# A change to a kernel

A Trainium2 kernel in raw Bass. Each change is traced through the code before it is run; then its result is given, and at the end why.

## The inputs

From the reference program:

~~~python
D_MODEL = 1024
BATCH = 1
SEQ = 1024
DEPTH = 1
CHUNK = 64
Q_BLOCK = 128
D_MIX = D_MODEL
GLA_WIDTH = D_MIX // 2
GLA_HEADS = 4
GLA_DV = GLA_WIDTH // GLA_HEADS
GLA_DK = GLA_DV // 2
GLA_LOWRANK = 16
GLA_TAU = 16.0
DIFF_WIDTH = D_MIX - GLA_WIDTH
DIFF_HEADS = 4
DIFF_DV = DIFF_WIDTH // DIFF_HEADS
DIFF_DQK = DIFF_DV // 2
ROPE_DIM = DIFF_DQK // 4
ROPE_THETA = 500000.0
MEM_LEN = 256
CROSS_HEADS = 4
CROSS_DH = D_MODEL // CROSS_HEADS
EPS = 1e-6
GLA_QK = GLA_HEADS * GLA_DK
DIFF_QK = DIFF_HEADS * 2 * DIFF_DQK
IN_SPLITS = (GLA_QK, GLA_QK, GLA_WIDTH, GLA_WIDTH, GLA_LOWRANK,
             DIFF_QK, DIFF_QK, DIFF_WIDTH, DIFF_WIDTH)
D_IN = 2 * GLA_QK + 2 * GLA_WIDTH + GLA_LOWRANK + 2 * DIFF_QK + 2 * DIFF_WIDTH
kernel_name = "hybrid_gla_diffattn_parallel_heads"
_drawn_inputs = setup_inputs
def setup_inputs(seed: int = 0) -> dict:
    key = jax.random.key(seed)
    ks = jax.random.split(key, 24)
    f32 = jnp.float32
    nrm = lambda k, shape, scale: jax.random.normal(k, shape, f32) * scale
    x = jax.random.normal(ks[0], (BATCH, SEQ, D_MODEL), f32)
    mem = jax.random.normal(ks[1], (BATCH, MEM_LEN, D_MODEL), f32)
    start = jax.random.randint(ks[2], (BATCH, 1), 0, 1024, dtype=jnp.int32)
    positions = (start + jnp.arange(SEQ, dtype=jnp.int32)[None, :]).astype(jnp.int32)
    return {
        "x": x,
        "mem": mem,
        "positions": positions,
        "norm_mix_w": 1.0 + nrm(ks[3], (DEPTH, D_MODEL), 0.02),
        "w_in": nrm(ks[4], (DEPTH, D_MODEL, D_IN), D_MODEL ** -0.5),
        "w_alpha2": nrm(ks[5], (DEPTH, GLA_LOWRANK, GLA_QK), GLA_LOWRANK ** -0.5),
        "b_alpha2": nrm(ks[6], (DEPTH, GLA_QK), 0.1),
        "gla_norm_w": 1.0 + nrm(ks[7], (DEPTH, GLA_DV), 0.02),
        "lam_q1": nrm(ks[8], (DEPTH, DIFF_DQK), 0.1),
        "lam_k1": nrm(ks[9], (DEPTH, DIFF_DQK), 0.1),
        "lam_q2": nrm(ks[10], (DEPTH, DIFF_DQK), 0.1),
        "lam_k2": nrm(ks[11], (DEPTH, DIFF_DQK), 0.1),
        "diff_norm_w": 1.0 + nrm(ks[12], (DEPTH, DIFF_DV), 0.02),
        "w_out": nrm(ks[13], (DEPTH, D_MIX, D_MODEL), D_MIX ** -0.5),
        "norm_cross_w": 1.0 + nrm(ks[14], (DEPTH, D_MODEL), 0.02),
        "norm_mem_w": 1.0 + nrm(ks[15], (DEPTH, D_MODEL), 0.02),
        "w_cq": nrm(ks[16], (DEPTH, D_MODEL, D_MODEL), D_MODEL ** -0.5),
        "w_ckv": nrm(ks[17], (DEPTH, D_MODEL, 2 * D_MODEL), D_MODEL ** -0.5),
        "w_co": nrm(ks[18], (DEPTH, D_MODEL, D_MODEL), D_MODEL ** -0.5),
        "final_norm_w": 1.0 + nrm(ks[19], (D_MODEL,), 0.02),
    }
def setup_inputs(seed=0):
    import zlib
    import numpy as np
    out = dict(_drawn_inputs(seed))
    spreads = {}
    factors = {'norm_mix_w': 3.011,
     'b_alpha2': 3.294,
     'gla_norm_w': 7.163,
     'lam_k1': 8.0,
     'lam_q2': 8.0,
     'diff_norm_w': 8.0,
     'norm_cross_w': 8.0,
     'norm_mem_w': 8.0,
     'final_norm_w': 2.838}
    for name, (base, spread) in spreads.items():
        noise = np.random.default_rng([zlib.crc32(name.encode()), seed]).standard_normal(out[name].shape)
        drawn = base * np.exp(spread * noise) if base else spread * noise
        out[name] = __import__('jax').numpy.asarray(drawn.astype(out[name].dtype))
    for name, factor in factors.items():
        out[name] = (out[name] * factor).astype(out[name].dtype)
    return out
~~~

## The kernel

This version passes the check below. Parts that the changes do not touch are left out, as marked.

~~~python
import math
from contextlib import ExitStack
import numpy as np
from concourse import mybir
F32 = mybir.dt.float32
F32R = mybir.dt.float32r
BF16 = mybir.dt.bfloat16
I32 = mybir.dt.int32
U32 = mybir.dt.uint32
ALU = mybir.AluOpType
ACT = mybir.ActivationFunctionType
AX = mybir.AxisListType
P = 128
S, D, M = 1024, 1024, 256
TT, KT, MT = S // P, D // P, M // P
EPS = 1e-6
CH = 64
GH, GDK, GDV, RANK = 4, 64, 128, 16
DH_N, DQK, DV = 4, 64, 128
XH, XD = 4, 256
ROPE, THETA = 16, 500000.0
LAM_INIT = 0.8 - 0.6 * math.exp(0.0)
NPAIR = GH // 2
NCH = S // CH
GLA_STEPS, DIFF_STEPS = NPAIR * TT, DH_N * TT
NEG = -1e30
C_GQ, C_GK, C_GV, C_GG, C_GA, C_DQ = 0, 256, 512, 1024, 1536, 1552
WC = 512
NW = 13
NRAW = 4
NSTAGE = 4
NV = 11
GROUPS = [("gqk",)] + [("gla", p) for p in range(NPAIR)] + [("diff", h) for h in range(DH_N)]
GROUPS += [("ck", 0), ("ck", 1), ("cv", 0), ("cv", 1), ("out", 0), ("out", 1)]
GROUPS += [("cq", 0), ("cq", 1), ("cq", 0), ("co", 0), ("co", 1), ("cq", 1), ("co", 0), ("co", 1)]
def group_stages():
    use = [[("G0", n, k) for n in range(2) for k in range(KT)]]
    use += [[("proj", p * TT + t) for t in range(TT)] for p in range(NPAIR)]
    use += [[("proj", GLA_STEPS + h * TT + t) for t in range(TT)] for h in range(DH_N)]
    use += [[("K", 4 * g + c) for c in range(4)] for g in range(2)]
    use += [[("V", g, m) for m in range(MT)] for g in range(2)]
    use += [[("X", g, t) for t in range(TT)] for g in range(2)]
    asked = [[[("Q", half, 2 * g + c // 2, c % 2) for c in range(4)] for g in range(2)] for half in range(2)]
    mapped = [[[("C", half, g, t) for t in range(TT // 2)] for g in range(2)] for half in range(2)]
    return use + [*asked[0], asked[1][0], *mapped[0], asked[1][1], *mapped[1]]
def stages():
    def tr(t):
        return [("tr", t, 0), ("tr", t, 1)]
# ... lines 49 to 70 left out
    def turned_maps(i):
        return [("T", i, g) for g in range(i % TT // 4 + 1)]
    last = DIFF_STEPS - 1
# ... lines 74 to 87 left out
    plan.extend([("K", 1), ("pvvar", last - 1), *turned_maps(last), ("pvfin", last - 1), ("K", 2), ("PV", last)])
# ... lines 89 to 104 left out
    def query(u, d):
        return ("Q", u // XH, u % XH, d)
    def split(u, d):
        return ("Qe", u // XH, u % XH, d)
    def head(kind, u):
        return (kind, u // XH, u % XH)
    def turned(u):
        return [(*head("PT", u), m) for m in range(MT)]
    def mixed_values(u):
        return [(*head("O", u), d) for d in range(2)]
    def attend(u):
        plan.extend([query(u + 1, 0), head("SC", u)] + (turned(u - 1) if u % XH else []))
        plan.extend([split(u + 1, 0), head("soft", u), query(u + 1, 1), split(u + 1, 1)])
        plan.extend(mixed_values(u - 1) if u % XH else [])
# ... lines 119 to 121 left out
    last = XH - 1
# ... lines 123 to 132 left out
    last = 2 * XH - 1
# ... lines 134 to 140 left out
    use = group_stages()
    place = {stage: n for n, stage in enumerate(plan)}
    def behind(stage):
        n = place[stage]
        if stage[0] == "proj" and stage[1] > GLA_STEPS:
            while plan[n][0] != "E":
                n += 1
        elif stage[0] == "proj":
            ends = ("o",)
            while n + 1 < len(plan) and not (plan[n][0] in ends and plan[n + 1][0] not in ends):
                n += 1
        elif stage[0] == "Q":
            n = place[("Qe", *stage[1:])]
        return plan[n]
    after = {}
    for g in range(2, len(use)):
        before = use[g - 1]
# ... lines 158 to 168 left out
    for stage in plan:
# ... lines 170 to 174 left out
PLAN = with_weights(stages())
SEEN = {}
NTH = {}
# ... lines 178 to 180 left out
def at(kind, *which):
    return NTH[(kind, *which)]
def rings(kinds):
    out = {}
    for stage in PLAN:
        if stage[0] in kinds:
            out[stage] = len(out)
    return out
TR = rings({"T", "MT", "HT", "PT"})
PJ = rings({"K", "V", "X", "Q", "O", "C"})
PJ_BANKS = (0, 2, 3, 1)
GROUP_OF = {stage: g for g, use in enumerate(group_stages()) for stage in use}
FIRST_USE = {use[0] for use in group_stages()} | {("Ca", 1, 0, 0)}
LAST_USE = {use[-1] for use in group_stages()}
SPLIT = rings({"Ke", "V", "Qe", "O"})
def late_banks():
    bank = {stage: PJ_BANKS[n % 4] for stage, n in PJ.items()}
    a, b, c, d = (PJ_BANKS[(PJ[("Q", 1, XH - 1, 0)] + n) % 4] for n in range(4))
    bank[("C", 1, 0, 0)], bank[("C", 1, 0, 1)], bank[("C", 1, 0, 2)] = a, 4, 5
    for h in (XH - 2, XH - 1):
        bank[("O", 1, h, 0)], bank[("O", 1, h, 1)] = ((b, c), (d, b))[h - XH + 2]
    later = [("C", 1, 0, 3)] + [("C", 1, 1, t) for t in range(4)]
    for stage, n in zip(later, (c, d, b, a, 4)):
        bank[stage] = n
    before, held = {}, {}
    for stage in PLAN:
        if stage[0] == "Ca":
            stage = ("C", *stage[1:])
        if stage in PJ and stage not in before:
            before[stage] = held.get(bank[stage])
            held[bank[stage]] = stage
    return bank, before
LATE_BANK, LATE_BEFORE = late_banks()
def new_states(s):
    n = 2 * (s % TT) + 1
    return [n, n + 1] if n + 1 < NCH else [n]
def state_no(s, n):
    return s // TT * (NCH - 1) + n
def wait(eng, sem, value):
    if value > 0:
        eng.wait_ge(sem, value)
def build(nc, a, out):
    with ExitStack() as ctx:
        def sb(name, shape, dt=F32, stack=ctx):
            return stack.enter_context(nc.sbuf_tensor(name, shape, dt))
        def sem(name):
            return ctx.enter_context(nc.semaphore(name))
        bank0 = ctx.enter_context(nc.psum_tensor("bank0", [P, 512], F32))
        bank1 = ctx.enter_context(nc.psum_tensor("bank1", [P, 512], F32))
        wide = ctx.enter_context(nc.psum_tensor("banks2to5", [P, 4, 512], F32))
        last2 = ctx.enter_context(nc.psum_tensor("banks6to7", [P, 2, 512], F32))
        banks = [bank0[:, :], bank1[:, :]] + [wide[:, j, :] for j in range(4)] + [last2[:, j, :] for j in range(2)]
# ... lines 233 to 237 left out
        ident = sb("ident", [P, P])
# ... lines 239 to 285 left out
        qkT_hi = sb("qkT_hi", [P, 2, S], F32R, part1)
        qkT_lo = sb("qkT_lo", [P, 2, S], F32R, part1)
# ... lines 288 to 320 left out
        v2 = sb("v2", [P, 2, 2, 256], F32R, zone_b)
# ... lines 322 to 341 left out
        mixed = nc.dram_tensor("mixed", (S, D), F32, kind="Internal").ap()
# ... lines 343 to 361 left out
        w_act, w_dve, w_used = sem("w_hi_ready"), sem("w_lo_ready"), sem("w_used")
# ... lines 363 to 366 left out
        g0_pe, g0_dve = sem("gqk_pe"), sem("gqk_done")
        prep_dve = sem("gla_zeros")
        qk_act, qk_dve = sem("gla_qk_hi"), sem("gla_qk_lo")
        kd_pe, kd_act, kd_dve = sem("kendT_pe"), sem("kendT_hi"), sem("kendT_lo")
        pj_pe, pj_act, pj_dve = sem("proj_pe"), sem("proj_act"), sem("proj_dve")
        sc_pe, sc_cp, sc_act, sc_dve = sem("gla_scores_pe"), sem("gla_masked"), sem("gla_scores_hi"), sem("gla_scores_lo")
        kv_pe, st_dve, st_act, stl_dve = sem("gla_kv_pe"), sem("state_ready"), sem("state_hi"), sem("state_lo")
        o_pe, o_sum, o_act, o_dve, o_pool, of_dve = (sem(n) for n in (
            "gla_out_pe", "gla_out_summed", "gla_out_squares", "gla_out_var", "gla_out_rsqrt", "gla_out_done"))
        ring_pe, ring_act, ring_dve = sem("turned_pe"), sem("turned_hi"), sem("turned_lo")
        tq_pe, tq_act, tq_dve = sem("diff_qkT_pe"), sem("diff_qkT_hi"), sem("diff_qkT_lo")
        s_pe, s_max, s_act, s_dve = sem("scores_pe"), sem("scores_max"), sem("scores_exp"), sem("maps_combined")
        pv_pe, pv_sum, pv_act, pv_dve, pv_pool, pf_dve = (sem(n) for n in (
            "pv_pe", "pv_summed", "pv_squares", "pv_var", "pv_rsqrt", "pv_done"))
        pr_pe, pr_act, pr_dve = sem("late_proj_pe"), sem("late_proj_hi"), sem("late_proj_done")
# ... lines 382 to 407 left out
        def cols(t, n=1):
            return slice(t * P, (t + n) * P)
        def input_dest(t, kk):
            hi, lo, c = (actT_hi, actT_lo, cols(t)) if t < TT else (memT_hi, memT_lo, cols(t - TT))
            return hi[:, 4 * kk:4 * kk + 4, c], lo[:, 4 * kk:4 * kk + 4, c]
        def ring_job(stage):
            kind, *w = stage
            ps = banks[6 + TR[stage] % 2]
            if kind == "T":
                i, g = w
                n = min(4, i % TT + 1 - 4 * g)
                ps = ps[:, 0:n * P].rearrange("p (j c) -> p j c", j=n)
                return prT_hi[:, 4 * g:4 * g + n, :], prT_lo[:, 4 * g:4 * g + n, :], ps
            if kind == "PT":
                return cpT_hi[:, w[2], :], cpT_lo[:, w[2], :], ps
            t, kk = w
            c = cols(t if kind == "MT" else t % 4)
            return (actT_hi[:, 4 * kk:4 * kk + 4, c], actT_lo[:, 4 * kk:4 * kk + 4, c],
                    ps.rearrange("p (j c) -> p j c", j=4))
        def query_keys(i):
            c = cols(i % TT)
            return qkT_hi[:, :, c], qkT_lo[:, :, c], bank1[:, 0:256].rearrange("p (j c) -> p j c", j=2)
        def late_job(stage):
            kind, *w = stage
            ps = banks[LATE_BANK[stage]]
            if kind == "K":
                return ck_hi[:, w[0], :], ck_lo[:, w[0], :], ps[:, 0:M], None
            if kind == "V":
                c = slice(WC * w[0], WC * w[0] + WC)
                return cv_hi[:, w[1], c], cv_lo[:, w[1], c], ps, None
            if kind == "Q":
                return cq_hi[:, w[2], :], cq_lo[:, w[2], :], ps, XD ** -0.5
            d = 2 * w[1] + w[2]
            return actT_hi[:, d, 512:1024], actT_lo[:, d, 512:1024], ps, None
        block = ctx.enter_context(nc.Block())
        @block.sync
        def _(sp):
            def load_input(t):
                src = a["x"][0, cols(t), :] if t < TT else a["mem"][0, cols(t - TT), :]
                sp.dma_start(stage_in[:, t % NSTAGE, :], src).then_inc(d_stage[t % NSTAGE], 16)
            def load_weight(n):
                if n < len(GROUPS) * KT:
                    src, _ = weight_tile(n)
                    dst = w_raw[:, n % NRAW, :]
                    if len(src.shape) == 3:
                        dst = dst.rearrange("p (j c) -> p j c", j=src.shape[1])
                    sp.dma_start(dst, src).then_inc(d_raw[n % NRAW], 16)
            load_input(0)
            load_input(1)
# ... lines 457 to 478 left out
            for stage in PLAN:
# ... lines 480 to 496 left out
                elif kind == "pvfin":
                    i = w[0]
                    h, t = divmod(i, TT)
                    sp.wait_ge(pf_dve, at("pvfin", i))
                    sp.dma_start(mixed[cols(t), GH * GDV + P * h:GH * GDV + P * h + P],
                                 mix_out[:, P * (i % 4):P * (i % 4) + P]).then_inc(d_mixd[i % 4], 16)
                elif kind == "loadm":
                    t = w[0]
                    if t == 0:
                        for j in range(2):
                            sp.wait_ge(d_mixg[j], 16 * GLA_STEPS // 2)
                        for j in range(4):
                            sp.wait_ge(d_mixd[j], 16 * DIFF_STEPS // 4)
                    else:
                        if t >= 2:
                            sp.wait_ge(ring_pe, TR[("MT", t - 2, 1)] + 1)
                    sp.dma_start((tile_a, tile_b)[t % 2][:, :], mixed[cols(t), :]).then_inc(d_tile[t % 2], 16)
                elif kind == "loadx":
                    if w[0] == 0:
                        sp.wait_ge(pr_pe, PJ[("V", 1, MT - 1)] + 1)
                    sp.dma_start(x_res[:, w[0], :], a["x"][0, cols(w[0]), :]).then_inc(d_xres[w[0]], 16)
                elif kind == "loadw":
                    sp.wait_ge(ring_pe, TR[("MT", TT - 1, 1)] + 1)
                    sp.dma_start(tile_b[:, :], a["final_norm_w"].partition_broadcast(P)).then_inc(d_fw, 16)
                elif kind == "fin":
                    sp.wait_ge(fo_dve, at("fin", w[0]))
                    sp.dma_start(out[0, cols(w[0]), :], x_res[:, w[0], :]).then_inc(d_out, 16)
            sp.wait_ge(d_out, 16 * TT)
        @block.gpsimd
        def _(pool):
            pool.memset(ident[:, :], 0.0).then_inc(pool_c, 1)
            pool.memset(gla_mask[:, :], 1.0).then_inc(pool_c, 1)
            pool.memset(neg_half[:, :], -0.5).then_inc(pool_c, 1)
            pool.wait_ge(pool_c, 3)
            pool.affine_select(out=ident[:, :], in_=ident[:, :], compare_op=ALU.not_equal, fill=1.0,
                               base=0, pattern=[[-1, P]], channel_multiplier=1).then_inc(pool_c, 1)
            pool.affine_select(out=gla_mask[:, :], in_=gla_mask[:, :], compare_op=ALU.is_ge, fill=0.0,
                               base=0, pattern=[[1, P]], channel_multiplier=-1).then_inc(pool_c, 1)
            pool.wait_ge(pool_c, 5)
            pool.memset(gla_mask[0:CH, CH:P], 0.0).then_inc(pool_c, 1)
            def rsqrt(dst, src, n, sem_in, value, sem_out):
                pool.wait_ge(sem_in, value)
                pool.tensor_tensor(dst, src, neg_half[:, 0:n], ALU.pow).then_inc(sem_out, 1)
            for stage in PLAN:
                kind, *w = stage
                if kind == "sq":
                    c = slice(w[0], w[0] + 1)
                    rsqrt(rs_in[:, c], var_in[:, c], 1, var_ok, at("sq", w[0]), rs_ok)
                elif kind == "o":
                    j = w[0] % 2
                    rsqrt(rs_o[:, j, :], var_o[:, j, :], 2, o_dve, at("o", w[0]), o_pool)
                elif kind == "PV":
                    j = w[0] % 2
                    rsqrt(rs_o[:, j, 0:1], var_o[:, j, 0:1], 1, pv_dve, at("PV", w[0]), pv_pool)
                elif kind == "nsq":
                    c = slice(w[0], w[0] + 1)
                    rsqrt(rs_x[:, c], var_x[:, c], 1, n_dve, at("nsq", w[0]), n_pool)
                elif kind == "fin":
                    c = slice(TT + w[0], TT + w[0] + 1)
                    rsqrt(rs_x[:, c], var_x[:, c], 1, f_dve, at("fin", w[0]), f_pool)
        @block.scalar
        def _(act):
            steps = [0]
            def then_wait(ins):
                steps[0] += 1
                ins.then_inc(act_step, 1)
                act.wait_ge(act_step, steps[0])
            squared = []
            def square(src, total, sem_done, value):
                if squared:
                    act.wait_ge(*squared.pop())
                n = src.shape[-1]
                act.activation(junk[:, 0:n], src, ACT.Square, accum_out=total).then_inc(sem_done, 1)
                squared.append((sem_done, value))
            def copy(dst, src, scale=1.0):
                return act.activation(dst, src, ACT.Copy, scale=scale)
            for stage in PLAN:
# ... lines 574 to 618 left out
                elif kind == "qk":
# ... lines 620 to 627 left out
                    copy(q_hi[:, s % 2, 0:4:3, :], q_dec[:, p, cols(t)].rearrange("p (j c) -> p j c", j=2))
                    copy(k_hi[:, s % 2, :], k_inv[:, p, cols(t)]).then_inc(qk_act, 1)
                elif kind == "kdT":
                    s = w[0]
                    act.wait_ge(kd_pe, s + 1)
                    if s >= 2:
                        act.wait_ge(kv_pe, at("kv", s - 2))
                    copy(ke_hi[:, s % 2, :], bank1[:, 0:P]).then_inc(kd_act, 1)
                elif kind == "proj" and w[0] < GLA_STEPS:
                    s = w[0]
                    act.wait_ge(pj_pe, s + 1)
                    if s >= 2:
                        act.wait_ge(o_pe, at("o", s - 2))
                    copy(v2[:, s % 2, 0, :], bank0[:, 0:256])
                    if s:
                        act.wait_ge(pj_dve, s)
                    act.activation(tanh_g[:, :], bank0[:, 256:512], ACT.Tanh, scale=0.5).then_inc(pj_act, 1)
                elif kind == "sc":
                    s = w[0]
                    act.wait_ge(sc_cp, s + 1)
                    if s:
                        act.wait_ge(o_pe, at("o", s - 1))
                    copy(sc_hi[:, :, :], sc_f[:, :, :]).then_inc(sc_act, 1)
                elif kind == "kv":
                    s = w[0]
                    for n in new_states(s):
                        act.wait_ge(st_dve, state_no(s, n))
                        if s >= 2:
                            act.wait_ge(o_pe, at("o", s - 2))
                        copy(st2[:, n % 4, 0, :], state[:, n % 2, :]).then_inc(st_act, 1)
                elif kind == "o":
                    s = w[0]
                    act.wait_ge(o_sum, s + 1)
                    for hh in range(2):
                        square(o_f[:, s % 2, hh, :], sq_o[:, s % 2, hh:hh + 1], o_act, 2 * s + hh + 1)
                elif kind == "proj":
                    s = w[0]
                    i = s - GLA_STEPS
                    act.wait_ge(pj_pe, s + 1)
                    wait(act, tq_pe, i - 1)
                    copy(qk_tok[:, i % 2, :, ROPE:DQK],
                         bank0[:, 0:256].rearrange("p (j c) -> p j c", j=4)[:, :, ROPE:DQK])
                    wait(act, pv_pe, i - NV + TT)
                    copy(dv2[:, i % NV, 0, :], bank0[:, 256:384])
                    act.wait_ge(pj_dve, s)
                    act.activation(tanh_g[:, 0:P], bank0[:, 384:512], ACT.Tanh, scale=0.5).then_inc(pj_act, 1)
                elif kind == "TQK":
                    i = w[0]
                    act.wait_ge(tq_pe, i + 1)
                    if i == 0:
                        act.wait_ge(qk_dve, GLA_STEPS)
                        act.wait_ge(kd_pe, GLA_STEPS)
                    wait(act, s_pe, i)
                    hi, _, ps = query_keys(i)
                    copy(hi, ps).then_inc(tq_act, 1)
                elif kind in ("T", "MT", "HT", "PT"):
                    act.wait_ge(ring_pe, TR[stage] + 1)
                    if stage == ("T", 0, 0):
                        act.wait_ge(of_dve, GLA_STEPS)
                    elif kind == "T":
                        act.wait_ge(pv_pe, w[0])
                    elif kind == "MT":
                        act.wait_ge(pj_pe, GLA_STEPS + DIFF_STEPS)
                    elif kind == "HT":
                        act.wait_ge(pr_pe, PJ[("X", 1, w[0])] + 1 if w[0] < 4 else PJ[("Q", 0, 3, 1)] + 1)
                    elif w[1] or w[0]:
                        prev = ("O", w[0], w[1] - 1, 1) if w[1] else ("O", 0, XH - 1, 1)
                        act.wait_ge(pr_pe, PJ[prev] + 1)
                    hi, _, ps = ring_job(stage)
                    copy(hi, ps).then_inc(ring_act, 1)
                elif kind == "E":
                    i = w[0]
                    n = P * (i % TT + 1)
                    act.wait_ge(s_max, i + 1)
                    if i:
                        act.wait_ge(ring_pe, TR[("T", i - 1, (i - 1) % TT // 4)] + 1)
                    for m in range(2):
                        last = act.activation(
# ... lines 706 to 709 left out
                elif kind == "PV":
                    i = w[0]
                    act.wait_ge(pv_sum, i + 1)
                    square(pv_f[:, i % 2, :], sq_o[:, i % 2, 0:1], pv_act, i + 1)
                elif kind in ("Ke", "V", "Qe", "O"):
                    job = (kind[0], *w) if kind in ("Ke", "Qe") else stage
                    act.wait_ge(pr_pe, PJ[job] + 1)
                    if stage == ("Ke", 0):
                        act.wait_ge(pf_dve, DIFF_STEPS)
                    if stage == ("O", 0, 0, 0):
                        act.wait_ge(pr_pe, PJ[("X", 1, TT - 1)] + 1)
                    if stage == ("O", 1, 0, 0):
                        act.wait_ge(pr_pe, PJ[("C", 0, 1, 3)] + 1)
                    if kind == "Qe" and w[0] + w[1]:
                        prev = ("SC", w[0], w[1] - 1) if w[1] else ("SC", 0, XH - 1)
                        act.wait_ge(x_pe, at(*prev))
                    hi, _, ps, scale = late_job(job)
                    copy(hi, ps, 1.0 if scale is None else scale).then_inc(pr_act, 1)
                elif kind == "nsq":
                    t = w[0]
                    g = ("X", 1, t)
                    act.wait_ge(pr_dve, PJ[g] + 1)
                    square(x_res[:, t, :], sq_x[:, t:t + 1], n_act, at("nsq", t))
                elif kind == "soft":
                    u = at("soft", *w)
                    act.wait_ge(x_max, u)
                    if u > 1:
                        act.wait_ge(ring_pe, TR[("PT", *divmod(u - 2, XH), 1)] + 1)
                    else:
                        act.wait_ge(ring_pe, TR[("MT", TT - 2, 1)] + 1)
                    for j in range(4):
                        t = 4 * w[0] + j
# ... lines 742 to 751 left out
        def _(dve):
            steps = [0]
            def then_wait(ins):
                steps[0] += 1
                ins.then_inc(dve_step, 1)
                dve.wait_ge(dve_step, steps[0])
            def lo_part(dst, src, hi, scale=None):
                if scale is None:
                    return dve.tensor_tensor(dst, src, hi.bitcast(F32), ALU.subtract)
                return dve.scalar_tensor_tensor(dst, src, scale, hi.bitcast(F32), ALU.mult, ALU.subtract)
            for stage in PLAN:
# ... lines 763 to 846 left out
                elif kind == "gsum":
# ... lines 848 to 856 left out
                    G = g_l[:, :, :].rearrange("p a (j c) -> p (a j) c", c=CH)
# ... lines 858 to 865 left out
                elif kind == "G0e":
                    n, c = w
                    g0 = 4 * n + c
                    ps = banks[4 + g0 % 4]
                    t = slice(512 * n, 512 * n + 512)
                    dve.wait_ge(g0_pe, g0 + 1)
                    dve.wait_ge(ge_dve, n + 1)
                    if c < NPAIR:
                        dve.scalar_tensor_tensor(q_dec[:, c, t], ps, GDK ** -0.5, q_dec[:, c, t],
# ... lines 875 to 889 left out
                elif kind == "qk":
# ... lines 891 to 893 left out
                    lo_part(q_lo[:, s % 2, 0:4:3, :], q_dec[:, p, cols(t)].rearrange("p (j c) -> p j c", j=2),
                            q_hi[:, s % 2, 0:4:3, :])
                    lo_part(k_lo[:, s % 2, :], k_inv[:, p, cols(t)], k_hi[:, s % 2, :]).then_inc(qk_dve, 1)
                elif kind == "kdT":
                    s = w[0]
                    dve.wait_ge(kd_act, s + 1)
                    lo_part(ke_lo[:, s % 2, :], bank1[:, 0:P], ke_hi[:, s % 2, :]).then_inc(kd_dve, 1)
                elif kind == "proj" and w[0] < GLA_STEPS:
                    s = w[0]
                    dve.wait_ge(pj_act, s + 1)
                    lo_part(v2[:, s % 2, 1, :], bank0[:, 0:256], v2[:, s % 2, 0, :])
                    wait(dve, of_dve, s - 1)
                    dve.scalar_tensor_tensor(gate[:, 256 * (s % 2):256 * (s % 2) + 256], tanh_g[:, :], 1.0,
                                             bank0[:, 256:512], ALU.add, ALU.mult).then_inc(pj_dve, 1)
                elif kind == "sc":
                    s = w[0]
# ... lines 910 to 914 left out
                    dve.wait_ge(sc_act, s + 1)
                    lo_part(sc_lo[:, :, :], sc_f[:, :, :], sc_hi[:, :, :]).then_inc(sc_dve, 1)
                elif kind == "kv":
                    s = w[0]
# ... lines 919 to 1014 left out
                elif kind == "pvfin":
                    i = w[0]
                    dve.wait_ge(pv_pool, i + 1)
                    if i < 4:
                        dve.wait_ge(d_mixg[i // 2], 16 * GLA_STEPS // 2)
                    else:
                        dve.wait_ge(d_mixd[i % 4], 16 * (i // 4))
# ... lines 1022 to 1024 left out
                elif kind in ("Ke", "V", "Qe", "O"):
                    job = (kind[0], *w) if kind in ("Ke", "Qe") else stage
                    hi, lo, ps, scale = late_job(job)
                    dve.wait_ge(pr_act, SPLIT[stage] + 1)
                    lo_part(lo, ps, hi, scale).then_inc(pr_dve, 1)
                elif kind in ("X", "C"):
                    g, t = w[-2], w[-1] + (4 * w[0] if kind == "C" else 0)
                    dve.wait_ge(pr_pe, PJ[stage] + 1)
                    if kind == "X" and g == 0:
                        dve.wait_ge(d_xres[t], 16)
                    ps = banks[LATE_BANK[stage]]
# ... lines 1036 to 1065 left out
        def _(pe):
            def mm3(dst, l_hi, l_lo, r_hi, r_lo, start, stop):
                pe.matmul(dst, l_hi, r_hi, start=start, stop=False)
                pe.matmul(dst, l_hi, r_lo, start=False, stop=False)
                return pe.matmul(dst, l_lo, r_hi, start=False, stop=stop)
            def project(stage, dst, stationary, moving, first=0, end=KT):
                g = GROUP_OF[("C", *stage[1:]) if stage[0] == "Ca" else stage]
                for k in range(first, end):
# ... lines 1074 to 1080 left out
                    if stage in LAST_USE:
                        last.then_inc(w_used, 1)
                return last
            def signal(ins, stage, sem_done):
                if stage in LAST_USE:
                    pe.wait_ge(w_used, (GROUP_OF[stage] + 1) * KT)
                    pe.nop().then_inc(sem_done, 1)
                else:
                    ins.then_inc(sem_done, 1)
            def weights(c, n=P):
                return lambda k, slot: (w_hi[:, slot, c:c + n], w_lo[:, slot, c:c + n])
            def activations(c):
                return lambda k, slot: (actT_hi[:, k, c], actT_lo[:, k, c])
            def memory_tokens(c):
                return lambda k, slot: (memT_hi[:, k, c], memT_lo[:, k, c])
            def late_bank(stage):
                if LATE_BEFORE[stage] is not None:
                    pe.wait_ge(pr_dve, PJ[LATE_BEFORE[stage]] + 1)
                return banks[LATE_BANK[stage]]
            def turn(stage, parts):
                wait(pe, ring_dve, TR[stage] - 1)
                ps = banks[6 + TR[stage] % 2]
                for j, src in enumerate(parts):
                    last = pe.transpose(ps[:, cols(j)], src, ident[:, :])
                last.then_inc(ring_pe, 1)
            for stage in PLAN:
                kind, *w = stage
                if kind == "vec":
# ... lines 1109 to 1111 left out
                    pe.transpose(banks[2][:, 0:28], vec_rows[:, :], ident[0:28, 0:28])
                    pe.transpose(banks[2][:, 28:36], pos_rows[:, :], ident[0:TT, 0:TT]).then_inc(vec_pe, 1)
                elif kind == "tr":
                    t, kk = w
                    pe.wait_ge(scaled, at("scale", t))
                    wait(pe, tr_dve, at(*stage) - 2)
                    for j in range(4):
                        last = pe.transpose(banks[kk][:, cols(j)], stage_in[:, t % NSTAGE, cols(4 * kk + j)],
# ... lines 1120 to 1137 left out
                elif kind == "G0":
# ... lines 1139 to 1144 left out
                    for c in range(4):
                        if k == 0:
                            wait(pe, g0_dve, 4 * n + c - 3)
                        last = mm3(banks[4 + c], w_hi[:, k, cols(c)], w_lo[:, k, cols(c)],
                                   actT_hi[:, k, t], actT_lo[:, k, t], k == 0, k == KT - 1)
                        if k == KT - 1 and n + c < 4:
                            last.then_inc(g0_pe, 1)
                    if n == 1:
                        last.then_inc(w_used, 1)
                    if n == 1 and k == KT - 1:
                        pe.wait_ge(w_used, KT)
                        pe.nop().then_inc(g0_pe, 1)
                elif kind == "kdT":
                    s = w[0]
                    p, t = divmod(s, TT)
                    if s == 0:
                        pe.wait_ge(g0_dve, 8)
                    wait(pe, kd_dve, s)
                    pe.transpose(bank1[:, 0:P], k_end[:, p, cols(t)], ident[:, :]).then_inc(kd_pe, 1)
                elif kind == "proj":
                    s = w[0]
                    wait(pe, pj_dve, s)
                    if s == 0:
                        pe.wait_ge(tr_dve, at("tr", TT + 1, 1))
# ... lines 1169 to 1171 left out
                elif kind == "sc":
                    s = w[0]
                    pe.wait_ge(qk_dve, s + 1)
                    wait(pe, sc_cp, s)
                    if s == 0:
                        pe.wait_ge(z_act, 2)
# ... lines 1178 to 1185 left out
                elif kind == "kv":
                    s = w[0]
                    j = s % 2
                    pe.wait_ge(kd_dve, s + 1)
                    pe.wait_ge(pj_dve, s + 1)
                    wait(pe, st_dve, state_no(s - 1, new_states(s - 1)[-1]) if s else 0)
                    if s == 0:
                        pe.wait_ge(g0_dve, 8)
# ... lines 1194 to 1200 left out
                elif kind == "o":
# ... lines 1202 to 1205 left out
                    pe.wait_ge(stl_dve, state_no(s, 2 * t + 1))
                    wait(pe, o_sum, s)
                    if s == 0:
                        pe.wait_ge(g0_dve, 8)
# ... lines 1210 to 1229 left out
                elif kind == "TQK":
                    i = w[0]
                    pe.wait_ge(pj_dve, GLA_STEPS + i + 1)
                    wait(pe, tq_dve, i)
                    wait(pe, pv_sum, i - 2)
                    if i == 0:
                        pe.wait_ge(kd_dve, GLA_STEPS)
                    tok = qk_tok[:, i % 2, :, :].rearrange("p (j m) c -> p j (m c)", j=2)
                    for j in range(2):
                        last = pe.transpose(bank1[:, cols(j)], tok[:, j, :], ident[:, :])
                    last.then_inc(tq_pe, 1)
                elif kind == "S":
                    i = w[0]
                    t = i % TT
                    n = P * (t + 1)
                    pe.wait_ge(tq_dve, i + 1)
                    wait(pe, s_act, i)
                    if i == 0:
                        pe.wait_ge(dve_c, 1)
                        pe.wait_ge(st_dve, state_no(GLA_STEPS - 1, NCH - 1))
                    for g in range(0, n, 512):
                        keys = slice(g, min(g + 512, n))
# ... lines 1252 to 1265 left out
                elif kind == "T":
                    i, g = w
                    pe.wait_ge(s_dve, i + 1)
                    if i == 0:
                        pe.wait_ge(o_sum, GLA_STEPS)
                    turn(stage, [prob[:, 0, cols(b)] for b in range(4 * g, min(4 * g + 4, i % TT + 1))])
                elif kind == "PV":
                    i = w[0]
                    t = i % TT
                    pe.wait_ge(ring_dve, TR[("T", i, t // 4)] + 1)
                    wait(pe, pv_sum, i)
                    pe.wait_ge(tq_dve, min(i + 3, DIFF_STEPS))
                    for b in range(t + 1):
                        v = (i - t + b) % NV
# ... lines 1280 to 1283 left out
                elif kind == "K":
                    ps = late_bank(stage)
                    if w[0] == 0:
                        pe.wait_ge(pj_dve, GLA_STEPS + DIFF_STEPS)
                    if w[0] == 1:
                        pe.wait_ge(s_act, DIFF_STEPS)
# ... lines 1290 to 1344 left out
                    def outputs(k, slot):
                        if kind == "Ca" and k == 0:
                            pe.wait_ge(pr_dve, PJ[("O", half, 1, 1)] + 1)
                        if kind == "C" and k % 2 == 0:
                            pe.wait_ge(pr_dve, PJ[("O", half, k // 2, 1)] + 1)
                        return actT_hi[:, k, 512 + P * t:640 + P * t], actT_lo[:, k, 512 + P * t:640 + P * t]
# ... lines 1351 to 1357 left out
NAMES = ["x", "mem", "positions", "norm_mix_w", "w_in", "w_alpha2", "b_alpha2", "gla_norm_w", "lam_q1", "lam_k1",
         "lam_q2", "lam_k2", "diff_norm_w", "w_out", "norm_cross_w", "norm_mem_w", "w_cq", "w_ckv", "w_co",
         "final_norm_w"]
def kernel(**inputs):
# ... lines 1362 to 1365 left out
    for name in NAMES:
        array = np.ascontiguousarray(inputs[name])
        arrays[f"in_{name}"] = array
        args[name] = nc.dram_tensor(f"in_{name}", array.shape, mybir.dt.from_np(array.dtype),
                                    kind="ExternalInput").ap()
    out = nc.dram_tensor("out", (1, S, D), F32, kind="ExternalOutput").ap()
# ... lines 1372 to 1375 left out
~~~

## The check

Each version is built for the chip and then run in the instruction-level simulator with its race detector on. The run must end, and the outputs must be finite and agree with the reference within bounds. A version can fail by a data race, a semaphore race, a deadlock, NaN or inf, wrong values, a read of memory that it has not written, or a refusal by the build. The simulator fills memory that was never written with NaN and refuses most reads of bytes that still belong to an earlier tile. The race detector takes semaphore waits and drains, with what follows from them, as order. Queue order serves between TensorE's matmuls and transposes, except in the row-tile case below; on another engine it does not order a compute instruction's write after an earlier compute instruction's read, whatever the distance. It also counts as data races, when nothing orders them, two engines on one PSUM bank and 32-partition quadrant, reads included; two matmuls from different row tiles of one tiling mode into one bank and quadrant; and two Pool instructions in which different Q7 cores both read or both write the same 16 partitions, the cores being counted from each operand's start partition. A wait on an engine's compute instruction covers its earlier compute instructions. Most reads of SBUF or PSUM bytes last written under another tensor's name are refused, padding included.

## Change 1, to the kernel above

~~~diff
--- before.py
+++ after.py
@@ -186,6 +186,7 @@
         if stage[0] in kinds:
             out[stage] = len(out)
     return out
+TQK_BANK = [1, 7] + [7 if i % TT < 4 else 1 for i in range(DIFF_STEPS - 2)]
 TR = rings({"T", "MT", "HT", "PT"})
 PJ = rings({"K", "V", "X", "Q", "O", "C"})
 PJ_BANKS = (0, 2, 3, 1)
@@ -211,6 +212,15 @@
             held[bank[stage]] = stage
     return bank, before
 LATE_BANK, LATE_BEFORE = late_banks()
+def own_signals(kinds):
+    count, out = 0, {}
+    for stage in PLAN:
+        if stage[0] in kinds:
+            count += stage not in LAST_USE
+            out[stage] = count
+    return out
+PROJ_DONE = own_signals({"proj"})
+LATE_DONE = own_signals({"K", "V", "X", "Q", "O", "C"})
 def new_states(s):
     n = 2 * (s % TT) + 1
     return [n, n + 1] if n + 1 < NCH else [n]
@@ -369,6 +379,7 @@
         qk_act, qk_dve = sem("gla_qk_hi"), sem("gla_qk_lo")
         kd_pe, kd_act, kd_dve = sem("kendT_pe"), sem("kendT_hi"), sem("kendT_lo")
         pj_pe, pj_act, pj_dve = sem("proj_pe"), sem("proj_act"), sem("proj_dve")
+        v_act, v_dve = sem("gla_values_hi"), sem("gla_values_ready")
         sc_pe, sc_cp, sc_act, sc_dve = sem("gla_scores_pe"), sem("gla_masked"), sem("gla_scores_hi"), sem("gla_scores_lo")
         kv_pe, st_dve, st_act, stl_dve = sem("gla_kv_pe"), sem("state_ready"), sem("state_hi"), sem("state_lo")
         o_pe, o_sum, o_act, o_dve, o_pool, of_dve = (sem(n) for n in (
@@ -415,6 +426,7 @@
             ps = banks[6 + TR[stage] % 2]
             if kind == "T":
                 i, g = w
+                ps = banks[6 + g]
                 n = min(4, i % TT + 1 - 4 * g)
                 ps = ps[:, 0:n * P].rearrange("p (j c) -> p j c", j=n)
                 return prT_hi[:, 4 * g:4 * g + n, :], prT_lo[:, 4 * g:4 * g + n, :], ps
@@ -426,7 +438,7 @@
                     ps.rearrange("p (j c) -> p j c", j=4))
         def query_keys(i):
             c = cols(i % TT)
-            return qkT_hi[:, :, c], qkT_lo[:, :, c], bank1[:, 0:256].rearrange("p (j c) -> p j c", j=2)
+            return qkT_hi[:, :, c], qkT_lo[:, :, c], banks[TQK_BANK[i]][:, 0:256].rearrange("p (j c) -> p j c", j=2)
         def late_job(stage):
             kind, *w = stage
             ps = banks[LATE_BANK[stage]]
@@ -439,6 +451,12 @@
                 return cq_hi[:, w[2], :], cq_lo[:, w[2], :], ps, XD ** -0.5
             d = 2 * w[1] + w[2]
             return actT_hi[:, d, 512:1024], actT_lo[:, d, 512:1024], ps, None
+        def matmuls_done(stage):
+            if stage in LAST_USE:
+                return w_used, (GROUP_OF[stage] + 1) * KT
+            if stage[0] == "proj":
+                return pj_pe, PROJ_DONE[stage]
+            return pr_pe, LATE_DONE[stage]
         block = ctx.enter_context(nc.Block())
         @block.sync
         def _(sp):
@@ -513,7 +531,7 @@
                     sp.dma_start((tile_a, tile_b)[t % 2][:, :], mixed[cols(t), :]).then_inc(d_tile[t % 2], 16)
                 elif kind == "loadx":
                     if w[0] == 0:
-                        sp.wait_ge(pr_pe, PJ[("V", 1, MT - 1)] + 1)
+                        sp.wait_ge(*matmuls_done(("V", 1, MT - 1)))
                     sp.dma_start(x_res[:, w[0], :], a["x"][0, cols(w[0]), :]).then_inc(d_xres[w[0]], 16)
                 elif kind == "loadw":
                     sp.wait_ge(ring_pe, TR[("MT", TT - 1, 1)] + 1)
@@ -635,10 +653,10 @@
                     copy(ke_hi[:, s % 2, :], bank1[:, 0:P]).then_inc(kd_act, 1)
                 elif kind == "proj" and w[0] < GLA_STEPS:
                     s = w[0]
-                    act.wait_ge(pj_pe, s + 1)
+                    act.wait_ge(*matmuls_done(stage))
                     if s >= 2:
                         act.wait_ge(o_pe, at("o", s - 2))
-                    copy(v2[:, s % 2, 0, :], bank0[:, 0:256])
+                    copy(v2[:, s % 2, 0, :], bank0[:, 0:256]).then_inc(v_act, 1)
                     if s:
                         act.wait_ge(pj_dve, s)
                     act.activation(tanh_g[:, :], bank0[:, 256:512], ACT.Tanh, scale=0.5).then_inc(pj_act, 1)
@@ -663,7 +681,7 @@
                 elif kind == "proj":
                     s = w[0]
                     i = s - GLA_STEPS
-                    act.wait_ge(pj_pe, s + 1)
+                    act.wait_ge(*matmuls_done(stage))
                     wait(act, tq_pe, i - 1)
                     copy(qk_tok[:, i % 2, :, ROPE:DQK],
                          bank0[:, 0:256].rearrange("p (j c) -> p j c", j=4)[:, :, ROPE:DQK])
@@ -687,12 +705,12 @@
                     elif kind == "T":
                         act.wait_ge(pv_pe, w[0])
                     elif kind == "MT":
-                        act.wait_ge(pj_pe, GLA_STEPS + DIFF_STEPS)
+                        act.wait_ge(*matmuls_done(("proj", GLA_STEPS + DIFF_STEPS - 1)))
                     elif kind == "HT":
-                        act.wait_ge(pr_pe, PJ[("X", 1, w[0])] + 1 if w[0] < 4 else PJ[("Q", 0, 3, 1)] + 1)
+                        act.wait_ge(*matmuls_done(("X", 1, w[0]) if w[0] < 4 else ("Q", 0, 3, 1)))
                     elif w[1] or w[0]:
                         prev = ("O", w[0], w[1] - 1, 1) if w[1] else ("O", 0, XH - 1, 1)
-                        act.wait_ge(pr_pe, PJ[prev] + 1)
+                        act.wait_ge(*matmuls_done(prev))
                     hi, _, ps = ring_job(stage)
                     copy(hi, ps).then_inc(ring_act, 1)
                 elif kind == "E":
@@ -713,13 +731,13 @@
                     square(pv_f[:, i % 2, :], sq_o[:, i % 2, 0:1], pv_act, i + 1)
                 elif kind in ("Ke", "V", "Qe", "O"):
                     job = (kind[0], *w) if kind in ("Ke", "Qe") else stage
-                    act.wait_ge(pr_pe, PJ[job] + 1)
+                    act.wait_ge(*matmuls_done(job))
                     if stage == ("Ke", 0):
                         act.wait_ge(pf_dve, DIFF_STEPS)
                     if stage == ("O", 0, 0, 0):
-                        act.wait_ge(pr_pe, PJ[("X", 1, TT - 1)] + 1)
+                        act.wait_ge(*matmuls_done(("X", 1, TT - 1)))
                     if stage == ("O", 1, 0, 0):
-                        act.wait_ge(pr_pe, PJ[("C", 0, 1, 3)] + 1)
+                        act.wait_ge(*matmuls_done(("C", 0, 1, 3)))
                     if kind == "Qe" and w[0] + w[1]:
                         prev = ("SC", w[0], w[1] - 1) if w[1] else ("SC", 0, XH - 1)
                         act.wait_ge(x_pe, at(*prev))
@@ -868,7 +886,10 @@
                     g0 = 4 * n + c
                     ps = banks[4 + g0 % 4]
                     t = slice(512 * n, 512 * n + 512)
-                    dve.wait_ge(g0_pe, g0 + 1)
+                    if g0 == 7:
+                        dve.wait_ge(w_used, KT)
+                    else:
+                        dve.wait_ge(g0_pe, g0 + 1)
                     dve.wait_ge(ge_dve, n + 1)
                     if c < NPAIR:
                         dve.scalar_tensor_tensor(q_dec[:, c, t], ps, GDK ** -0.5, q_dec[:, c, t],
@@ -900,9 +921,10 @@
                     lo_part(ke_lo[:, s % 2, :], bank1[:, 0:P], ke_hi[:, s % 2, :]).then_inc(kd_dve, 1)
                 elif kind == "proj" and w[0] < GLA_STEPS:
                     s = w[0]
+                    dve.wait_ge(v_act, s + 1)
+                    lo_part(v2[:, s % 2, 1, :], bank0[:, 0:256], v2[:, s % 2, 0, :]).then_inc(v_dve, 1)
+                    wait(dve, of_dve, s - 1)
                     dve.wait_ge(pj_act, s + 1)
-                    lo_part(v2[:, s % 2, 1, :], bank0[:, 0:256], v2[:, s % 2, 0, :])
-                    wait(dve, of_dve, s - 1)
                     dve.scalar_tensor_tensor(gate[:, 256 * (s % 2):256 * (s % 2) + 256], tanh_g[:, :], 1.0,
                                              bank0[:, 256:512], ALU.add, ALU.mult).then_inc(pj_dve, 1)
                 elif kind == "sc":
@@ -1029,7 +1051,7 @@
                     lo_part(lo, ps, hi, scale).then_inc(pr_dve, 1)
                 elif kind in ("X", "C"):
                     g, t = w[-2], w[-1] + (4 * w[0] if kind == "C" else 0)
-                    dve.wait_ge(pr_pe, PJ[stage] + 1)
+                    dve.wait_ge(*matmuls_done(stage))
                     if kind == "X" and g == 0:
                         dve.wait_ge(d_xres[t], 16)
                     ps = banks[LATE_BANK[stage]]
@@ -1082,10 +1104,7 @@
                         last.then_inc(w_used, 1)
                 return last
             def signal(ins, stage, sem_done):
-                if stage in LAST_USE:
-                    pe.wait_ge(w_used, (GROUP_OF[stage] + 1) * KT)
-                    pe.nop().then_inc(sem_done, 1)
-                else:
+                if stage not in LAST_USE:
                     ins.then_inc(sem_done, 1)
             def weights(c, n=P):
                 return lambda k, slot: (w_hi[:, slot, c:c + n], w_lo[:, slot, c:c + n])
@@ -1098,8 +1117,12 @@
                     pe.wait_ge(pr_dve, PJ[LATE_BEFORE[stage]] + 1)
                 return banks[LATE_BANK[stage]]
             def turn(stage, parts):
-                wait(pe, ring_dve, TR[stage] - 1)
-                ps = banks[6 + TR[stage] % 2]
+                kind, *w = stage
+                if kind == "T":
+                    wait(pe, ring_dve, TR[("T", w[0], 0)])
+                else:
+                    wait(pe, ring_dve, TR[stage] - 1)
+                ps = banks[6 + (w[1] if kind == "T" else TR[stage] % 2)]
                 for j, src in enumerate(parts):
                     last = pe.transpose(ps[:, cols(j)], src, ident[:, :])
                 last.then_inc(ring_pe, 1)
@@ -1151,9 +1174,6 @@
                             last.then_inc(g0_pe, 1)
                     if n == 1:
                         last.then_inc(w_used, 1)
-                    if n == 1 and k == KT - 1:
-                        pe.wait_ge(w_used, KT)
-                        pe.nop().then_inc(g0_pe, 1)
                 elif kind == "kdT":
                     s = w[0]
                     p, t = divmod(s, TT)
@@ -1187,7 +1207,7 @@
                     s = w[0]
                     j = s % 2
                     pe.wait_ge(kd_dve, s + 1)
-                    pe.wait_ge(pj_dve, s + 1)
+                    pe.wait_ge(v_dve, s + 1)
                     wait(pe, st_dve, state_no(s - 1, new_states(s - 1)[-1]) if s else 0)
                     if s == 0:
                         pe.wait_ge(g0_dve, 8)
@@ -1231,12 +1251,17 @@
                     i = w[0]
                     pe.wait_ge(pj_dve, GLA_STEPS + i + 1)
                     wait(pe, tq_dve, i)
-                    wait(pe, pv_sum, i - 2)
+                    if TQK_BANK[i] == 1:
+                        wait(pe, pv_sum, i - 2)
+                    elif i >= 2:
+                        wait(pe, ring_dve, TR[("T", i - 2, 0)])
                     if i == 0:
                         pe.wait_ge(kd_dve, GLA_STEPS)
+                    if i == 1:
+                        pe.wait_ge(o_sum, GLA_STEPS)
                     tok = qk_tok[:, i % 2, :, :].rearrange("p (j m) c -> p j (m c)", j=2)
                     for j in range(2):
-                        last = pe.transpose(bank1[:, cols(j)], tok[:, j, :], ident[:, :])
+                        last = pe.transpose(banks[TQK_BANK[i]][:, cols(j)], tok[:, j, :], ident[:, :])
                     last.then_inc(tq_pe, 1)
                 elif kind == "S":
                     i = w[0]
@@ -1266,8 +1291,8 @@
                 elif kind == "T":
                     i, g = w
                     pe.wait_ge(s_dve, i + 1)
-                    if i == 0:
-                        pe.wait_ge(o_sum, GLA_STEPS)
+                    if g:
+                        pe.wait_ge(tq_dve, i + 2 if i + 1 < DIFF_STEPS else DIFF_STEPS)
                     turn(stage, [prob[:, 0, cols(b)] for b in range(4 * g, min(4 * g + 4, i % TT + 1))])
                 elif kind == "PV":
                     i = w[0]
~~~

### Trace

**Step 1. The hunks in order.**
- `TQK_BANK`: bank 1 or 7 for each TQK step.
- `own_signals`, `PROJ_DONE`, `LATE_DONE`: counts of `pj_pe` and `pr_pe` increments that skip `LAST_USE` stages.
- New semaphores `v_act`, `v_dve`.
- `ring_job`: T stages use `banks[6 + g]`.
- `query_keys`: the source becomes `banks[TQK_BANK[i]]`.
- `matmuls_done`: returns `w_used`, `pj_pe` or `pr_pe` with a value.
- SP `loadx`: the wait goes through `matmuls_done`.
- ScalarE GLA `proj`: new wait form; the `v2` copy increments `v_act`.
- ScalarE diff `proj`, MT, HT, PT, Ke/V/Qe/O: waits go through `matmuls_done`.
- VectorE `G0e`: `g0 == 7` waits on `w_used >= KT`.
- VectorE GLA `proj`: `lo_part` waits on `v_act`, increments `v_dve`; the `pj_act` wait moves down. Bank 0.
- VectorE X/C: wait through `matmuls_done`.
- `signal` and `G0`: the wait on `w_used` and the nop are removed.
- `turn`: new bank and new `ring_dve` wait for T.
- TensorE `kv`: waits on `v_dve` in place of `pj_dve`.
- TensorE TQK and T: banks 1, 6, 7; waits on `pv_sum`, `ring_dve`, `o_sum`, `tq_dve`.

**Step 2. The `matmuls_done` counts.** `signal` now increments `sem_done` only `if stage not in LAST_USE`, and `own_signals` adds `stage not in LAST_USE`. For `proj`, the last uses are s = 7, 15, 23, ..., 47. So `PROJ_DONE` is 1 at s = 0, 7 at s = 6, still 7 at s = 7, and 8 at s = 8. TensorE increments `pj_pe` at s = 0..6, giving 7, then at s = 8, giving 8. The counts agree. Stage s = 7 has group 1 and waits for `w_used >= 16`. G0 gives 8 (`if n == 1: last.then_inc(w_used, 1)`, once per k) and `project` gives one per k under `if stage in LAST_USE`, 8 more. The removed line waited for the same value `(GROUP_OF[stage] + 1) * KT`, and the increment sits on the last matmul itself. Stage s = 47 has group 6 and waits for 56. Closed. Whether every late kind reaches `signal`, and whether waits on `pj_pe` or `pr_pe` remain with old values, lies in lines left out.

**Step 3. G0e with `g0 == 7`.** `g0_pe` is incremented under `if k == KT - 1 and n + c < 4`: four times for n = 0 and three times for n = 1 (c = 0, 1, 2), 7 in all. `g0` = 0..6 wait for 1..7. The eighth came from the removed nop. `dve.wait_ge(w_used, KT)` is met by the increment on `last` at n = 1, k = 7, c = 3, the matmul that ends bank 7. The wait names the right instruction.

**Step 4. GLA `proj` on bank 0, before the change.** ScalarE issues `copy(v2[:, s % 2, 0, :], bank0[:, 0:256])` and then `act.activation(tanh_g[:, :], bank0[:, 256:512], ACT.Tanh, scale=0.5).then_inc(pj_act, 1)`. VectorE began with `dve.wait_ge(pj_act, s + 1)`. A wait on an engine's compute instruction covers its earlier compute instructions, so both ScalarE reads of bank 0 were finished before VectorE touched the bank.

**Step 5. The same stage after the change.** Is the first VectorE read of bank 0 still ordered against the Tanh? Trip s = 0:
- ScalarE: `act.wait_ge(pj_pe, 1)`; the copy reads `bank0[:, 0:256]` and brings `v_act` to 1; `if s:` is false, so no wait; the Tanh reads `bank0[:, 256:512]` and brings `pj_act` to 1.
- VectorE: `dve.wait_ge(v_act, 1)`; `lo_part(v2[:, 0, 1, :], bank0[:, 0:256], v2[:, 0, 0, :])` reads bank 0 and brings `v_dve` to 1; `wait(dve, of_dve, -1)` emits nothing; only then `dve.wait_ge(pj_act, 1)`.

`bank0` is `[P, 512]` of F32, 2048 bytes per partition, one whole bank. Columns 0:256 and 256:512 lie in that bank, on all 128 partitions, so all four quadrants are shared. The wait on `v_act` covers the copy and what precedes it, and the Tanh follows the copy. In the other direction, ScalarE has no wait on `v_dve` between the copy and the Tanh. `v_dve` appears only in TensorE's `kv`.

Trip s = 1: ScalarE waits `pj_dve >= 1` before the Tanh. That increment belongs to the gate instruction of s = 0, which precedes `lo_part` of s = 1 and says nothing of it. Trip s = 15: `pj_dve >= 15` is again the gate of s = 14. The gap is the same on all 16 trips.

The Trainium skill, "PSUM — Partial Sum Buffer", states that two different engines on one bank and quadrant collide, a ScalarE read with a VectorE read included, and also when the columns are disjoint. The check counts that pair as a data race. Both instructions are released by the completion of the same copy. The suspicion does not close: the Tanh and `lo_part` are unordered on bank 0 from s = 0.

**Step 6. `kv` on `v_dve`.** `pe.wait_ge(v_dve, s + 1)` covers the low part of `v2`, and through `v_act` the high part. The next write of bank 0 still has `wait(pe, pj_dve, s)`, which follows the gate, the Tanh and `lo_part`. The `kv` matmuls are left out. The printed waits suffice for `v2`.

**Step 7. TQK banks.** `TQK_BANK[i]` for i >= 2 is 7 when `(i - 2) % 8 < 4`. So i = 0 takes bank 1, i = 1..5 bank 7, i = 6..9 bank 1, i = 10..13 bank 7, and i = 30, 31 bank 1. T stages with g = 1 exist for `i % TT >= 4` and write bank 7. Trip i = 5: `wait(pe, tq_dve, 5)` frees bank 7 from TQK 4, and `ring_dve >= TR[("T", 3, 0)]` covers all T readers up to step 2. Trip i = 10: `TR[("T", 8, 0)]` covers the readers of `("T", 7, 1)`, the last T on bank 7. Trip `("T", 4, 1)`: `tq_dve >= 6` covers the readers of TQK 5. Each use of bank 7 has a line in front of it. Whether `tq_dve >= i + 2` can be met depends on TQK i + 1 standing earlier in `PLAN`, which is left out.

**Step 8. `turn` for T.** `wait(pe, ring_dve, TR[("T", w[0], 0)])` covers all ring stages before `("T", i, 0)`, which frees bank 6 for g = 0 and earlier T uses of bank 7 for g = 1. For the first non-T stage, `TR[stage] - 1` leaves the stage just before uncovered, so the parity matters. Each head has 4·1 + 4·2 = 12 T stages, 48 in all; if all precede MT, `("T", 31, 1)` is number 47 on bank 7, and number 48 takes bank 6 after `ring_dve >= 47`, which covers `("T", 31, 0)`. That fits. The plan order is left out.

**Step 9. The moved `o_sum` wait.** It leaves `("T", 0, 0)` and enters TQK at `i == 1`. TensorE passes it before T 0 if TQK 1 stands earlier in `PLAN`, which is not printed. This stage comes after all GLA steps in any case.

**Step 10. Weighing.** Steps 2 and 3 find matching counts, and steps 7 to 9 leave only questions about the diff part that run later. Step 5 finds a missing order on every trip, independent of schedule, first met at GLA `proj` s = 0: the ScalarE Tanh on `bank0[:, 256:512]` against the VectorE `lo_part` on `bank0[:, 0:256]`. The forecast is that the race detector reports this PSUM bank conflict first.

Verdict before the run: it fails with a data race (chance of passing: 4 in 100).

### Result

The version failed with a data race.

~~~text
PsumBankConflict: PSUM bank conflict (core 0): DVE READ(bank0) and the earlier Activation READ(bank0) both use PSUM bank 0, partitions 0-31, and nothing orders them: the earlier instruction is Activation instruction #66 and engine DVE is only synchronized with Activation instructions through #65.
Prior Instruction I-859 : ACT Activation out=[dt.float32@tanh_g_set:[[256, 128], [1, 256]]] in=[dt.float32@bank0_set+256:[[512, 128], [1, 256]], 0, 0.5, 0] func=ActivationFunctionType.Tanh  update:S[proj_act]++1
Current Instruction I-2967 : DVE TensorTensor wait:S[gla_values_hi]>=1 out=[dt.float32r@v2_set+256:[[1024, 128], [1, 256]]] in=[dt.float32@bank0_set:[[512, 128], [1, 256]], dt.float32@v2_set:[[1024, 128], [1, 256]]] op=AluOpType.subtract  update:S[gla_values_ready]++1
~~~

## Trying a fix

Step 5 found this fault. The prior instruction, #66, is the s = 0 Tanh on bank0+256; the current one is `lo_part`, whose wait on gla_values_hi >= 1 reaches only #65, the copy. The Tanh needs a wait on `v_dve`, which keeps the early release of `kv`.

~~~diff
--- before.py
+++ after.py
@@ -660,4 +660,5 @@
                     if s:
                         act.wait_ge(pj_dve, s)
+                    act.wait_ge(v_dve, s + 1)
                     act.activation(tanh_g[:, :], bank0[:, 256:512], ACT.Tanh, scale=0.5).then_inc(pj_act, 1)
                 elif kind == "sc":
~~~

Bank 0 is now passed in one chain on every trip: copy, `lo_part`, Tanh, gate. `v_dve` reaches s + 1 from `lo_part`, which needs only the copy's `v_act`, so the new wait closes no cycle there. The order of VectorE's earlier stages in `PLAN` is not printed, but it already had to reach this stage. The main risk is a hidden fault in the diff part: bank 7, `TQK` against `T`, or an old count in left-out lines. Chance of passing: 77 in 100.

The patched version passed the check.

The run confirms that the wait on `v_dve` closes the conflict, and that no second fault showed behind it; the patched version was not run on a chip. The patch cures the fault: the Tanh now follows `lo_part`, and for `v2` `kv` still needs only `v_dve`. It gives up the overlap of those two bank 0 reads. `act.wait_ge(pj_dve, s)` before the Tanh is now implied by the new wait. The edits with `PROJ_DONE` and `TQK_BANK` were run only together with the others, never alone.

## Why change 1 failed

The rule comes from the check and the message: two engines unordered on one PSUM bank and quadrant conflict, reads included. The Trainium skill, "PSUM — Partial Sum Buffer", agrees and adds status 1004 and mostly wrong data. On a chip the run would be at risk of that whenever the two overlap in time (not run).

In the original kernel `dve.wait_ge(pj_act, s + 1)` stood before `lo_part` and protected both reads.

The trace in hindsight. The forecast was right, and step 5 decided it. One sentence of step 5 is loose: "Both instructions are released by the completion of the same copy" holds for `lo_part` only, since the Tanh has no wait on the copy and merely follows it in ScalarE's queue; the missing order is the same. The counts of steps 2, 3, 7 and 8 recount the same (`w_used` 16 and 56, seven `g0_pe` increments, 48 T stages). Steps 2, 6, 7, 8 and 9 rested partly on left-out lines: remaining waits, the `kv` matmuls and the order of `PLAN`. The patched version keeps all of those edits, so the simulator pass settles these doubts for the check, not for the chip. The trace named no second fault.

To carry over. When a consumer's wait is moved to an earlier instruction of the producing engine, list that engine's later accesses to the same PSUM bank and quadrant: a read of other columns of that bank still needs an order against the consumer's read.
